# A change to a kernel

A Trainium2 kernel in Tile for eight cores. Each change is traced through the code before it is run; then its result is given, and at the end why.

## The inputs

From the reference program:

~~~python
D_MODEL = 1024
BATCH = 1
SEQ = 256
DEPTH = 2
GRID_W = 64
CTX_LEN = 256
N_MIXERS = 2
HEAD_DIM = 64
N_HEADS = D_MODEL // HEAD_DIM
DECAY_LORA = 64
AAA_LORA = 64
GATE_LORA = 128
CONV_W = 3
N_EXPERTS = 16
N_GROUPS = 4
EXPERTS_PER_GROUP = N_EXPERTS // N_GROUPS
TOP_K = 2
EXPERT_DIM = 512
N_RWKV = (DEPTH + N_MIXERS - 1) // N_MIXERS
N_SCONV = DEPTH // N_MIXERS
RMS_EPS = 1e-6
GN_EPS = 64e-5
L2_EPS = 1e-12
kernel_name = 'hybrid_rwkv7_shortconv_grouped_moe_prefix_dit'
_drawn_inputs = setup_float32
def setup_float32(seed: int = 0) -> dict:
    key = jax.random.key(0)
    ks = iter(jax.random.split(key, 48))
    def nrm(shape, scale):
        return scale * jax.random.normal(next(ks), shape, jnp.float32)
    def uni(shape, lo, hi):
        return jax.random.uniform(next(ks), shape, jnp.float32, lo, hi)
    d, na, nb = D_MODEL, N_RWKV, N_SCONV
    inv = d ** -0.5
    return {
        'x': nrm((BATCH, SEQ, d), 1.0),
        'c': nrm((BATCH, d), 1.0),
        'ctx': nrm((BATCH, CTX_LEN, d), 1.0),
        'c_ctx': nrm((d,), 1.0),
        'ada_w': nrm((DEPTH, d, 6 * d), 0.5 * inv),
        'ada_b': nrm((DEPTH, 6 * d), 0.01),
        'norm_g': 1.0 + nrm((DEPTH, 2, d), 0.02),
        'rw_mu': uni((na, 6, d), 0.0, 1.0),
        'rw_w_rkv': nrm((na, 3, d, d), inv),
        'rw_w0': uni((na, 2, d), -6.0, -1.0),
        'rw_w1': nrm((na, 2, d, DECAY_LORA), inv),
        'rw_w2': nrm((na, 2, DECAY_LORA, d), 0.1 * DECAY_LORA ** -0.5),
        'rw_a0': nrm((na, 2, d), 0.1),
        'rw_a1': nrm((na, 2, d, AAA_LORA), inv),
        'rw_a2': nrm((na, 2, AAA_LORA, d), 0.5 * AAA_LORA ** -0.5),
        'rw_g1': nrm((na, d, GATE_LORA), inv),
        'rw_g2': nrm((na, GATE_LORA, d), GATE_LORA ** -0.5),
        'rw_k_k': 0.85 + nrm((na, d), 0.05),
        'rw_k_a': 1.0 + nrm((na, d), 0.05),
        'rw_r_k': nrm((na, N_HEADS, HEAD_DIM), 0.1),
        'rw_gn_w': 1.0 + nrm((na, d), 0.02),
        'rw_gn_b': nrm((na, d), 0.01),
        'rw_w_o': nrm((na, d, d), inv),
        'sc_w_in': nrm((nb, d, 3 * d), inv),
        'sc_conv': nrm((nb, CONV_W, d), CONV_W ** -0.5),
        'sc_w_out': nrm((nb, d, d), inv),
        'router_w': nrm((d, N_EXPERTS), inv),
        'router_b': nrm((N_EXPERTS,), 0.01),
        'moe_w_gate': nrm((DEPTH, N_EXPERTS, d, EXPERT_DIM), inv),
        'moe_w_up': nrm((DEPTH, N_EXPERTS, d, EXPERT_DIM), inv),
        'moe_w_down': nrm((DEPTH, N_EXPERTS, EXPERT_DIM, d), EXPERT_DIM ** -0.5),
        'final_g': 1.0 + nrm((d,), 0.02),
    }
def setup_float32(seed=0):
    import zlib
    import numpy as np
    out = dict(_drawn_inputs(seed))
    spreads = {}
    factors = {'rw_w1': 8.0,
     'rw_w2': 4.591,
     'rw_r_k': 3.033,
     'rw_gn_w': 11.347,
     'rw_gn_b': 40.907,
     'final_g': 23.84}
    for name, (base, spread) in spreads.items():
        noise = np.random.default_rng([zlib.crc32(name.encode()), seed]).standard_normal(out[name].shape)
        drawn = base * np.exp(spread * noise) if base else spread * noise
        out[name] = __import__('jax').numpy.asarray(drawn.astype(out[name].dtype))
    for name, factor in factors.items():
        out[name] = (out[name] * factor).astype(out[name].dtype)
    return out
def setup_inputs():
    return {k: jnp.asarray(v).astype(jnp.bfloat16) for k, v in setup_float32(0).items()}
~~~

## The kernel

This version passes the check below. Parts that the changes do not touch are left out, as marked.

~~~python
import math
import numpy as np
import ml_dtypes
import concourse.bass as bass
from concourse import mybir
from concourse.kernels.custom_comms.mesh import (
    tile_mesh_allgather_device,
    tile_mesh_alltoall_device,
)
BF = mybir.dt.bfloat16
HF = mybir.dt.float16
F32 = mybir.dt.float32
I32 = mybir.dt.int32
A = mybir.AluOpType
AF = mybir.ActivationFunctionType
AX = mybir.AxisListType
X8 = ("core_a", "core_b", "hbm")
GROUPS = [list(range(8))]
EHALF = math.exp(-0.5)
def input_shard_spec():
    return {
        "rw_w_rkv": (None, None, None, X8),
# ... lines 23 to 51 left out
def _masks():
    p = np.arange(128)[:, None] % 64
    f = np.arange(64)[None, :]
    sl, su, ge, le = (m.astype(np.float32) for m in (f < p, f > p, f >= p, f <= p))
    rows = []
    for ma, mt, mr in ((sl, su, ge), (su, sl, le)):
        rows += [ma] * 4 + [mt] * 4 + [mt] * 4 + [mr] * 4
    return np.concatenate(rows, 1).astype(ml_dtypes.bfloat16)
def bc(ap, n):
    return ap.to_broadcast(list(ap.shape[:-1]) + [n])
def kernel(tc, ins, outs):
    nc = tc.nc
    V, S, T, PO, SY = nc.vector, nc.scalar, nc.tensor, nc.gpsimd, nc.sync
# ... lines 65 to 71 left out
    with tc.sbuf_pool(name="keep", bufs=1) as kp, tc.psum_pool(name="ps", bufs=8) as pp:
        def ps(dt=F32, n=512):
            t = pp.tile([128, n], dt, name="ps", tag="ps")
            return t
        def warm(n, w, x):
            p = ps()
            for _ in range(n):
                T.matmul(p[:, 0:x.shape[-1]], lhsT=w, rhs=x, start=True, stop=True)
# ... lines 80 to 85 left out
        def kview(ap):
            return ap.rearrange("a (k p) -> (a k) p", p=128)
        cb = kp.tile([128, 578], BF, name="cb")
        v0 = kp.tile([16, 128], BF, name="v0")
        S.dma_start(out=v0[0:8, :], in_=kview(ins["c"][:, :]))
        S.dma_start(out=v0[8:16, :], in_=ins["c_ctx"][:].rearrange("(k p) -> k p", p=128))
        ada0 = xp.tile([128, 8, 256], BF, name="ada0")
        xt = xp.tile([128, 4, 1024], BF, name="xt")
# ... lines 94 to 97 left out
        v2 = kp.tile([96, 128], BF, name="v2")
        S.dma_start(out=v2[:], in_=ins["ada_b"][:, :].rearrange("l (t p) -> (l t) p", p=128))
        v1 = kp.tile([80, 128], BF, name="v1")
        S.dma_start(out=v1[0:32, :], in_=ins["norm_g"][:, :, :].rearrange("a b (k p) -> (a b k) p", p=128))
        S.dma_start(out=v1[32:80, :], in_=kview(ins["rw_mu"][0]))
        R_ng, R_mu = 0, 32
        v3 = kp.tile([32, 128], BF, name="v3")
        PO.memset(v3[:], 0.0)
        row = 0
        def vrow(ap2d):
            nonlocal row
            n = ap2d.shape[0]
            PO.dma_start(out=v3[row:row + n, :], in_=ap2d)
            r0 = row
            row += n
            return r0 + 80
        R_w0 = vrow(ins["rw_w0"][0])
        R_a0 = vrow(ins["rw_a0"][0])
        R_kk = vrow(ins["rw_k_k"][:, :])
        R_ka = vrow(ins["rw_k_a"][:, :])
        R_rk = vrow(ins["rw_r_k"][:, :, :].rearrange("a h n -> a (h n)"))
        R_gw = vrow(ins["rw_gn_w"][:, :])
        R_gb = vrow(ins["rw_gn_b"][:, :])
        R_cv = vrow(ins["sc_conv"][0])
        ident = cb[:, 0:128]
        eye64 = cb[:, 384:448]
        hsel = cb[:, 448:450]
        bdones = cb[:, 450:578]
        mb = lambda m, n: m.unsqueeze(1).to_broadcast([128, n, 64])
        xl = ep.tile([128, 8, 4, 66], HF, name="xl")
        xc = ep.tile([128, 8, 258], HF, name="xc")
        for p_ in (0, 65):
            PO.memset(xl[:, :, :, p_:p_ + 1], 0.0)
        for p_ in (0, 257):
            PO.memset(xc[:, :, p_:p_ + 1], 0.0)
        rmask = ep.tile([128, 8, 65], F32, name="rmask")
        PO.memset(rmask[:], 1.0)
        PO.memset(rmask[:, :, 0:1], 0.0)
        lws = []
        for d in range(2):
            lw = ep.tile([128, 8, 65], F32, name=f"lw{d}")
            PO.memset(lw[:, :, 0:1], 0.0)
            lws.append(lw)
        halfb = kp.tile([128, 1], F32, name="halfb")
        PO.memset(halfb[:], -0.5)
        ones = kp.tile([128, 128], BF, name="ones")
        PO.memset(ones[:], 1.0)
        identh = kp.tile([128, 128], HF, name="identh")
        V.tensor_copy(identh[:], ident)
        scT = kp.tile([128, 8, 2], HF, name="scT")
        th = kp.tile([128, 16], F32, name="th")
        p0 = ps(BF, 1024)
        T.transpose(p0[:, 0:16], v0[:], cb[0:16, 0:16])
        S.activation(th[:], p0[:, 0:16], AF.Tanh, scale=0.5)
        V.scalar_tensor_tensor(th[:], th[:], 1.0, p0[:, 0:16], A.add, A.mult)
        V.tensor_scalar(scT[:].rearrange("p k c -> p c k"), th[:].rearrange("p (c k) -> p c k", c=2), 0.5, None, A.mult)
        adab = kp.tile([128, 96], F32, name="adab")
        vt = kp.tile([128, 112], F32, name="vt")
        mods = kp.tile([128, 96], F32, name="mods")
        mods_c = kp.tile([128, 16], F32, name="mods_c")
        hown = kp.tile([128, 8, 32], F32, name="hown")
        G1 = kp.tile([128, 8, 2], F32, name="G1")
        def newton_rsqrt(pool, x, shape, nm):
            y = pool.tile(shape, F32, name=f"nr_y{nm}")
            t = pool.tile(shape, F32, name=f"nr_t{nm}")
            V.tensor_scalar(y[:].bitcast(I32), x.bitcast(I32), -0.5, float(0x5F3759DF), A.mult, A.add)
            for _ in range(2):
                V.scalar_tensor_tensor(t[:], x, -0.5, y[:], A.mult, A.mult)
                V.tensor_tensor(t[:], t[:], y[:], A.mult)
                V.scalar_tensor_tensor(y[:], t[:], 1.5, y[:], A.add, A.mult)
            return y
        win = kp.tile([128, 8, 3, 128], BF, name="win")
        wo = kp.tile([128, 8, 1024], BF, name="wo")
        mw = {}
        MOE_NAMES = ("moe_w_gate", "moe_w_up", "moe_w_down")
        def moe_tiles(pool, l):
            for e in range(2):
                for nm in MOE_NAMES:
                    W = ins[nm][l, e]
                    mw[(l, e, nm)] = pool.tile([128, W.shape[0] // 128, W.shape[1]], BF, name=f"{nm}{l}{e}")
        def load_moe(l, es=(0, 1), names=MOE_NAMES):
            for e in es:
                for nm in names:
                    SY.dma_start(out=mw[(l, e, nm)][:], in_=ins[nm][l, e].rearrange("(k p) n -> p k n", p=128))
        yg = kp.tile([128, 256], HF, name="yg")
        evb = kp.tile([128, 8, 10], F32, name="evb")
        mineb = kp.tile([128, 10], F32, name="mineb")
        if True:
# ... lines 186 to 189 left out
            mine0 = kp.tile([128, 4], F32, name="mine0")
            V.tensor_copy(mine0[:], pm[:, 0:4])
            ev0 = kp.tile([128, 8, 4], F32, name="ev0")
            tile_mesh_allgather_device(tc, ev0[:], mine0[:], "R p f -> S p R f", replica_groups=GROUPS)
            w1 = ep.tile([128, 8, 2, 64], BF, name="w1")
            a1 = ep.tile([128, 8, 2, 64], BF, name="a1")
            g1 = ep.tile([128, 8, 128], BF, name="g1")
            rkv = ep.tile([128, 3, 8, 128], BF, name="rkv")
            for t_ in (w1[:, 0, 0, 0:1], w1[:, 0, 1, 0:1], a1[:, 0, 0, 0:1], a1[:, 0, 1, 0:1], g1[:, 0, 0:1], rkv[:, 0, 0, 0:1], rkv[:, 1, 0, 0:1], rkv[:, 2, 0, 0:1]):
                PO.tensor_copy(t_, ev0[:, 0, 0:1])
            for d in range(2):
                SY.dma_start(out=w1[:, :, d, :], in_=ins["rw_w1"][0, d].rearrange("(k p) n -> p k n", p=128))
# ... lines 202 to 206 left out
            xo = xp.tile([32, 1024], BF, name="xo")
            SY.dma_start(out=xo[:], in_=ins["x"][0][bass.ds(pid * 32, 32), :])
            w2 = rp.tile([128, 128], BF, name="w2")
            SY.dma_start(out=w2[:], in_=ins["rw_w2"][0].rearrange("a r n -> (a r) n"))
            idf = kp.tile([128, 128], F32, name="idf")
            SY.dma_start(out=idf[:], in_=idf_d[:, :])
            a2 = rp.tile([128, 128], BF, name="a2")
            SY.dma_start(out=a2[:], in_=ins["rw_a2"][0].rearrange("a r n -> (a r) n"))
            g2 = rp.tile([128, 128], BF, name="g2")
# ... lines 216 to 223 left out
            muh = kp.tile([128, 48], F32, name="muh")
            mu1 = kp.tile([128, 48], F32, name="mu1")
            V.tensor_scalar(muh[:], mu, 0.5, None, A.mult)
            muF = kp.tile([128, 48], HF, name="muF")
# ... lines 228 to 235 left out
            ssq = kp.tile([128, 4], F32, name="ssq")
            xh = xp.tile([128, 4, 1024], HF, name="xh")
            for t in (0, 2):
                S.activation(xh[:, t, :], xt[:, t, :], AF.Square, accum_out=ssq[:, t:t + 1])
            for t in (1, 3):
                V.scalar_tensor_tensor(xh[:, t, :], xt[:, t, :], 1.0, xt[:, t, :], A.mult, A.mult, accum_out=ssq[:, t:t + 1])
            V.tensor_scalar(ssq[:], ssq[:], 1.0 / 1024, 1e-6, A.mult, A.add)
            rs = newton_rsqrt(kp, ssq[:], [128, 4], "x")
            for t in (0, 1, 2):
                V.tensor_scalar(xh[:, t, :], xt[:, t, :], rs[:, t:t + 1], None, A.mult)
            S.activation(xh[:, 3, :], xt[:, 3, :], AF.Copy, scale=rs[:, 3:4])
            xsl = ep.tile([128, 8, 4, 64], HF, name="xsl")
            xsc = ep.tile([128, 8, 256], HF, name="xsc")
            xno = ep.tile([128, 8, 64], HF, name="xno")
            xso = ep.tile([128, 8, 64], HF, name="xso")
            for k4 in range(2):
# ... lines 252 to 256 left out
                for kk in range(4):
                    k = k4 * 4 + kk
                    V.tensor_scalar(xl[:, k, :, 1:65], pl_[:, kk * 256:kk * 256 + 256].rearrange("p (a b) -> p a b", a=4), G1[:, k, 0:1], mods[:, k:k + 1], A.mult, A.add)
                    S.activation(xc[:, k, 1:257], pc_[:, kk * 256:kk * 256 + 256], AF.Identity, scale=G1[:, k, 1:2], bias=mods_c[:, k:k + 1])
                for sl in (slice(k4 * 4, k4 * 4 + 4),):
                    V.tensor_tensor(xsl[:, sl], xl[:, sl, :, 0:64], xl[:, sl, :, 2:66], A.add)
# ... lines 263 to 268 left out
            mkt = rp.tile([128, 2, 2, 8, 64], BF, name="mkt")
            PO.tensor_copy(mkt[:, 0, 0, 0, 0:1], xsl[:, 0, 0, 0:1])
            SY.dma_start(out=mkt[:].rearrange("p a b c d -> p (a b c d)"), in_=mask_d[:, :])
            mks = [(mkt[:, d, 0].rearrange("p (k j) c -> p k j c", k=2), mkt[:, d, 1]) for d in range(2)]
            xxo = xso
            plo = [ps() for _ in range(3)]
            for i, (wt, mi, n) in enumerate(((w1[:].rearrange("p k a b -> p k (a b)"), 3, 64), (a1[:].rearrange("p k a b -> p k (a b)"), 4, 64), (g1[:], 5, 32))):
                xm = ep.tile([128, 8, n], HF, name=f"xm{i}")
                (PO if mi == 5 else V).tensor_tensor(xm[:], xxo[:, :, 0:n], bc(muF[:, mi * 8:mi * 8 + 8].unsqueeze(2), n), A.mult)
                (PO if mi == 5 else V).tensor_tensor(xm[:], xm[:], xno[:, :, 0:n], A.add)
                for k in range(8):
                    T.matmul(plo[i][:, 0:n], lhsT=wt[:, k], rhs=xm[:, k, :], start=(k == 0), stop=(k == 7))
            lo = kp.tile([128, 160], HF, name="lo")
            S.activation(lo[:, 0:64], plo[0][:, 0:64], AF.Tanh)
            S.activation(lo[:, 128:160], plo[2][:, 0:32], AF.Tanh, scale=0.5)
            V.tensor_copy(lo[:, 64:128], plo[1][:, 0:64])
            evl = rp.tile([128, 8, 160], HF, name="evl")
# ... lines 286 to 291 left out
            moe_tiles(kp, 0)
            ada_v = [mw[(0, 1, "moe_w_gate")][:], mw[(0, 1, "moe_w_up")][:], mw[(0, 1, "moe_w_down")][:].rearrange("p k (b n) -> p (k b) n", n=256)[:, 0:8, :]]
            rwT = kp.tile([128, 8, 16], BF, name="rwT")
            for t_ in [rwT[:, 0, 0:1], wo[:, 0, 0:1], win[:, 0, 0, 0:1], win[:, 0, 1, 0:1], win[:, 0, 2, 0:1]] + [mw[(0, e, nm)][:, 0, 0:1] for e in range(2) for nm in MOE_NAMES]:
                PO.tensor_copy(t_, evl[:, 0, 0:1])
            SY.dma_start(out=ada_v[0], in_=ins["ada_w"][0].rearrange("(k p) n -> p k n", p=128)[:, :, bass.ds(pid * 512 + 2048, 512)])
            for a_, c0, n in ((1, 0, 512), (2, 512, 256)):
# ... lines 299 to 301 left out
            rbB = kp.tile([128, 16], BF, name="rbB")
            SY.dma_start(out=rbB[:], in_=ins["router_b"][:].unsqueeze(0).to_broadcast([128, 16]))
            fgB = kp.tile([128, 256], BF, name="fgB")
            for q in range(4):
                SY.dma_start(out=fgB[32 * q:32 * q + 32, :], in_=ins["final_g"][q * 256:(q + 1) * 256].unsqueeze(0).to_broadcast([32, 256]))
            tri = kp.tile([128, 16], F32, name="tri")
            SY.dma_start(out=tri[:], in_=tri_d[:, :])
            load_moe(0, (0,))
            for s_ in range(3):
                SY.dma_start(out=win[:, :, s_, :], in_=ins["sc_w_in"][0].rearrange("(k p) n -> p k n", p=128)[:, :, bass.ds(pid * 128 + s_ * 1024, 128)])
            sw = {}
            for nm, src, mi in (("k", rkv[:, 1], 1), ("r", rkv[:, 0], 0), ("v", rkv[:, 2], 2)):
                wa = ep.tile([128, 8, 128], HF, name=f"wa_{nm}")
                wb = ep.tile([128, 8, 128], HF, name=f"wb_{nm}")
                for k in range(8):
                    if nm == "r":
                        V.tensor_scalar(wa[:, k], src[:, k], mu1[:, mi * 8 + k:mi * 8 + k + 1], None, A.mult)
                    else:
                        S.activation(wa[:, k], src[:, k], AF.Copy, scale=mu1[:, mi * 8 + k:mi * 8 + k + 1])
                    V.tensor_scalar(wb[:, k], src[:, k], muh[:, mi * 8 + k:mi * 8 + k + 1], None, A.mult)
                sw[nm] = (wa, wb)
            def xrhs(k, lat):
                return (xl[:, k, :, 1:65], xsl[:, k]) if lat else (xc[:, k, 1:257], xsc[:, k])
            def proj(nm, lat, o):
                wa, wb = sw[nm]
                for k in range(8):
                    a_, b_ = xrhs(k, lat)
                    T.matmul(o, lhsT=wa[:, k], rhs=a_, start=(k == 0), stop=False)
                    T.matmul(o, lhsT=wb[:, k], rhs=b_, start=False, stop=(k == 7))
            def proj512(nm):
                p = ps()
                proj(nm, True, p[:, 0:256])
                proj(nm, False, p[:, 256:512])
                return p
            p0 = ps(BF, 1024)
            T.transpose(p0[:, 0:32], v3[:], cb[0:32, 0:32])
            V.tensor_copy(vt[:, 80:112], p0[:, 0:32])
            hb = kp.tile([128, 4], F32, name="hb")
            V.tensor_scalar(hb[:], vt[:, R_w0:R_w0 + 4], 0.5, None, A.mult)
            ka_h = kp.tile([128, 2], F32, name="ka_h")
            V.tensor_scalar(ka_h[:, 0:1], vt[:, R_ka:R_ka + 1], 0.5, None, A.mult)
            V.tensor_scalar(ka_h[:, 1:2], vt[:, R_ka:R_ka + 1], -0.5, 1.0, A.mult, A.add)
            kT = rp.tile([128, 512], HF, name="kT")
            kkr = rp.tile([128, 512], HF, name="kkr")
            rT = rp.tile([128, 256], HF, name="rT")
            vtk = rp.tile([128, 4, 128], HF, name="vtk")
            gT = rp.tile([128, 256], HF, name="gT")
# ... lines 349 to 351 left out
            sqk = le.tile([128, 512], BF, name="sqk")
            S.activation(sqk[:], pk[:], AF.Square, scale=vt[:, R_kk:R_kk + 1])
            V.tensor_scalar(kkr[:], pk[:], vt[:, R_kk:R_kk + 1], None, A.mult)
            pss = ps()
            for j in range(4):
                T.matmul(pss[:, j * 2:j * 2 + 2], lhsT=sqk[:, j * 128:(j + 1) * 128], rhs=hsel, start=True, stop=True)
            nk = le.tile([128, 8], F32, name="nk")
# ... lines 359 to 363 left out
            for d in range(2):
# ... lines 365 to 368 left out
                tz = le.tile([128, 512], F32, name=f"tz{d}")
                S.activation(tz[:], pz[:], AF.Tanh, scale=0.5, bias=hb[:, d:d + 1])
                pz = ps()
                for i, r_ in enumerate(half_(64, d)):
                    T.matmul(pz[:, i * 256:(i + 1) * 256], lhsT=a2[ds_, :], rhs=r_, start=True, stop=True)
                ta = le.tile([128, 512], HF, name=f"ta{d}")
                S.activation(ta[:], pz[:], AF.Tanh, scale=0.5, bias=hb[:, 2 + d:3 + d])
                lw = lws[d]
                V.tensor_scalar(lw[:, :, 1:65], c64(tz[:]), -0.5 * EHALF, -0.5 * EHALF, A.mult, A.add)
                cum = le.tile([128, 8, 65], F32, name=f"cum{d}")
                V.tensor_tensor_scan(cum[:].rearrange("p c t -> p (c t)"), rmask[:].rearrange("p c t -> p (c t)"), lw[:].rearrange("p c t -> p (c t)"), 0.0, A.mult, A.add)
                if d == 1:
                    sfx = le.tile([128, 8, 65], F32, name="sfx")
                    V.tensor_tensor(sfx[:], bc(cum[:, :, 64:65], 65), cum[:], A.subtract)
                    cum = sfx
                ep_ = le.tile([128, 8, 65], F32, name=f"ep{d}")
                S.activation(ep_[:], cum[:], AF.Exp)
                en_ = le.tile([128, 8, 65], F32, name=f"en{d}")
                S.activation(en_[:], cum[:], AF.Exp, scale=-1.0)
                ex, ic = (slice(0, 64), slice(1, 65)) if d == 0 else (slice(1, 65), slice(0, 64))
                ee, ei, en = ep_[:, :, ex], ep_[:, 0:4, ic], en_[:, :, ic]
                Dc = rp.tile([128, 8], F32, name=f"Dc{d}")
                S.activation(Dc[:], cum[:, :, 64] if d == 0 else cum[:, :, 0], AF.Exp)
                am = le.tile([128, 512], HF, name=f"am{d}")
                S.activation(am[:], ta[:], AF.Identity, scale=-0.5, bias=halfb[:])
                S.activation(ta[:], ta[:], AF.Identity, scale=ka_h[:, 0:1], bias=ka_h[:, 1:2])
                dec.append((ee, en, ei, am, ta, Dc))
            pgb = ps()
            T.matmul(pgb[:, 0:1], lhsT=g2[:], rhs=ones[:, 0:1], start=True, stop=True)
            gbh = kp.tile([128, 1], F32, name="gbh")
            S.activation(gbh[:], pgb[:, 0:1], AF.Copy, scale=0.5)
            S.activation(kT[:], pk[:], AF.Copy)
            prg = ps()
            proj("r", True, prg[:, 0:256])
            T.matmul(prg[:, 256:512], lhsT=g2[:], rhs=evl[:, :, 128:160], start=True, stop=True)
            S.activation(rT[:], prg[:, 0:256], AF.Copy)
            S.activation(gT[:], prg[:, 256:512], AF.Identity, scale=0.5, bias=gbh[:])
            pv = ps()
            proj("v", True, pv[:, 0:256])
# ... lines 408 to 411 left out
            kkT = le.tile([128, 512], HF, name="kkT")
# ... lines 413 to 419 left out
            vT = le.tile([128, 512], HF, name="vT")
# ... lines 421 to 430 left out
            for d in range(2):
                ee, en, ei, am, kd, Dc = dec[d]
                al = rp.tile([128, 512], BF, name=f"al{d}")
                V.tensor_tensor(c64(al[:]), c64(kkT[:]), ee, A.mult)
                rt = rp.tile([128, 256], BF, name=f"rt{d}")
                V.tensor_tensor(c64(rt[:]), c64(rT[:]), ei, A.mult)
                E_ = V if d == 0 else PO
                E_.tensor_tensor(am[:], am[:], kkT[:], A.mult)
                bt = rp.tile([128, 512], BF, name=f"bt{d}")
# ... lines 440 to 442 left out
                kt = rp.tile([128, 512], BF, name=f"kt{d}")
                V.tensor_tensor(c64(kt[:]), c64(kd[:]), en, A.mult)
                st.append((al, rt, bt, kt, Dc))
            bz = rp.tile([128, 256], HF, name="bz")
            PO.tensor_tensor(bz[:], kdl[0][:, 0:256], kdl[1][:, 0:256], A.add)
            PO.tensor_tensor(bz[:], bz[:], rT[:], A.mult)
            PO.tensor_scalar(bz[:], bz[:], vt[:, R_rk:R_rk + 1], None, A.mult)
            e1_cm.__exit__(None, None, None)
            ep_cm.__exit__(None, None, None)
            mp1_cm = tc.sbuf_pool(name="moe1", bufs=1, reuse_waits="tile")
            mp1 = mp1_cm.__enter__()
            moe_tiles(mp1, 1)
            load_moe(0, (1,))
            load_moe(1, (0,), MOE_NAMES[:1])
            lc_cm = tc.sbuf_pool(name="chunk", bufs=1, reuse_waits="tile")
            lc = lc_cm.__enter__()
            hs_ = lambda h: slice(h * 64, h * 64 + 64)
            u64 = lambda ap: ap.rearrange("p (u t) -> p u t", t=64)
# ... lines 461 to 463 left out
            def ymm(j, h, hf, lhsT, rhs, last):
                key = hf
                if not pyl_:
                    pyl_.append(pp.tile([128, 512], F32, name="pyl", tag="ps"))
                T.matmul(pyl_[0][hs_(hf), (j * 2 + h) * 64:(j * 2 + h + 1) * 64], lhsT=lhsT, rhs=rhs, start=key not in started, stop=last, skip_group_check=True)
                started.add(key)
            res = [None, None]
            def chunk_dir(d):
                al_, rt, bt, kt, Dc = st[d]
                mk1, mk2 = mks[d]
                Xt = lc.tile([128, 8, 128], HF, name=f"Xt{d}")
                btk = lc.tile([128, 8, 64], BF, name=f"btk{d}")
                ktk = lc.tile([128, 8, 64], BF, name=f"ktk{d}")
                LL = lc.tile([128, 2, 8, 64], HF, name=f"LL{d}")
                KR = lc.tile([128, 2, 8, 64], HF, name=f"KR{d}")
                def tok(*pairs):
                    for src, dst in pairs:
                        pt = ps(BF, 1024)
                        for j in range(4):
                            T.transpose(pt[:, j * 128:(j + 1) * 128], src[:, j * 128:(j + 1) * 128], ident)
                        S.activation(dst[:, :, 0:64].rearrange("p (h j) c -> p j h c", h=2), pt[:, 0:512].rearrange("p (j h c) -> p j h c", j=4, h=2), AF.Copy)
                if d == 0:
                    tok((kt, ktk), (al_, Xt))
                else:
                    tok((al_, Xt))
                pA = [ps() for _ in range(2)]
# ... lines 490 to 501 left out
                if d == 0:
                    tok((bt, btk))
                else:
                    tok((bt, btk), (kt, ktk))
                yield
# ... lines 507 to 520 left out
                LT = lc.tile([128, 8, 2, 64], HF, name=f"LT{d}_0")
                V.tensor_tensor(LT[:, :, 1, :], Lt, mb(eye64, 8), A.add)
                vh = lambda o, u: vtk[o, u % 4, (u // 4) * 64:(u // 4) * 64 + 64]
                def qmm(po, lhs, rhs):
                    for u in range(8):
                        for hf in range(2):
                            o = hs_(hf)
                            T.matmul(po[o, u * 64:u * 64 + 64], lhsT=lhs(o, u), rhs=rhs(o, u), start=True, stop=True)
                def square(L, lt, lv):
                    p1 = ps()
                    qmm(p1, lt, lambda o, u: L[o, u, :])
                    L2 = lc.tile([128, 8, 64], HF, name=f"L{d}_{lv%2}")
                    S.activation(L2[:], u64(p1[:]), AF.Copy)
                    return L2
# ... lines 535 to 538 left out
                if d == 0:
                    S.activation(LT[:, :, 0, :], u64(p2[:]), AF.Copy)
                else:
                    V.tensor_copy(LT[:, :, 0, :], u64(p2[:]))
                L = L2
                for h in range(2):
# ... lines 545 to 548 left out
                    else:
                        kru = lc.tile([128, 512], F32, name=f"kru{h}")
                        S.activation(kru[:], pB[h][:], AF.Copy)
                        PO.tensor_tensor(krf, kru[:], mkf, A.mult)
                yield
                for lv in range(1, 4):
                    L2 = square(L, lambda o, u: LT[o, u, 0, :], lv)
                    LTn = lc.tile([128, 8, 2, 64], HF, name=f"LT{d}_{lv%2}")
                    for half in range(2):
# ... lines 558 to 564 left out
                        if d == 0 or half == 0:
                            S.activation(LTn[:, us, 0, :], p2v[:, :, 0, :], AF.Copy)
                        else:
                            V.tensor_copy(LTn[:, us, 0, :], p2v[:, :, 0, :])
                        V.tensor_tensor(LTn[:, us, 1, :], p2v[:, :, 1, :], LT[:, us, 1, :], A.add)
# ... lines 570 to 575 left out
                    L, LT = L2, LTn
                Tt = LT[:, :, 1, :]
                L2 = square(L, lambda o, u: LT[o, u, 0, :], 4)
                for lv, Lx in ((4, L), (5, L2)):
                    p3 = ps()
                    qmm(p3, lambda o, u: Lx[o, u, :], lambda o, u: Tt[o, u, :])
                    Tn = lc.tile([128, 8, 64], HF, name=f"Tt{d}_{lv%2}x")
# ... lines 583 to 585 left out
                PQ = lc.tile([128, 8, 128], HF, name=f"PQ{d}")
                for half in range(2):
# ... lines 588 to 594 left out
                    if half == 0:
                        V.tensor_copy(PQ[:, half * 4:half * 4 + 4, :], pqv)
                    else:
                        S.activation(PQ[:, half * 4:half * 4 + 4, :], pqv, AF.Copy)
                yield
                pMH = [ps() for _ in range(2)]
                pR = [ps() for _ in range(2)]
                for j in range(4):
                    for kind in range(4):
                        for h in range(2):
                            for hf in range(2):
                                o, u = hs_(hf), h * 4 + j
                                js, js2 = slice(j * 64, j * 64 + 64), slice(256 + j * 64, 320 + j * 64)
                                if kind == 0:
                                    T.matmul(pMH[hf][hs_(h), js], lhsT=PQ[o, u, 0:64], rhs=btk[o, u, :], start=(j == 0), stop=False, skip_group_check=True)
                                elif kind < 3 and 2 * j + hf == (3 if d == 0 else 0):
                                    pass
                                elif kind == 1:
# ... lines 613 to 617 left out
                MT = lc.tile([128, 4, 2, 64], BF, name=f"MT{d}")
                RT = lc.tile([128, 2, 2, 64], HF, name=f"RT{d}")
# ... lines 620 to 627 left out
            while gens:
                rnd += 1
                if rnd == 6:
# ... lines 631 to 633 left out
                    bonus = rp.tile([128, 4], F32, name="bonus")
# ... lines 635 to 641 left out
            ysb = lc.tile([128, 4, 64], F32, name="ysb")
            bst = lc.tile([128, 4, 6], F32, name="bst")
            mv = lc.tile([128, 4, 2], F32, name="mv")
            def local(w):
                j, h = w // 2, w % 2
                u = h * 4 + j
                for d in range(2):
                    KR, PQ = res[d][4:6]
                    for hf in range(2):
                        o = hs_(hf)
                        ymm(j, h, hf, KR[o, h, 4 + j, :], PQ[o, u, 64:128], False)
                        ymm(j, h, hf, KR[o, h, 6 + j, :], vtk[o, j, h * 64:h * 64 + 64], d == 1)
            def base(w):
                V.scalar_tensor_tensor(ysb[:, w, :], vtk[:, w // 2, (w % 2) * 64:(w % 2) * 64 + 64], bonus[:, w:w + 1], pyl_[0][:, w * 64:w * 64 + 64], A.mult, A.add)
            pyS = [ps() for _ in range(2)]
            sst = set()
            def yst(d, c):
                j, hf = c // 2, c % 2
                for h in range(2):
                    o_ = pyS[h][hs_(hf), j * 64:j * 64 + 64]
                    T.matmul(o_, lhsT=res[d][2][hs_(h), j, hf, :], rhs=states[(d, c)][hs_(h), :], start=(h, hf) not in sst, stop=False, skip_group_check=True)
                    sst.add((h, hf))
                    T.matmul(o_, lhsT=st[d][1][hs_(h), c * 64:c * 64 + 64], rhs=states[(d, c)][hs_(h), :], start=False, stop=True, skip_group_check=True)
            for step in range(7):
                for d in range(2):
                    MT, pMH, RT, Dc = res[d][0:4]
                    order = [4, 5, 6, 7, 0, 1, 2, 3] if d == 0 else [7, 6, 5, 4, 3, 2, 1, 0]
                    c = order[step]
                    j, hf = c // 2, c % 2
                    pcs = slice(256 + j * 64, 320 + j * 64)
                    Sn = lc.tile([128, 64], HF, name=f"S{d}_{step}")
                    if step > 0:
                        So = states[(d, c)]
                        for h in range(2):
                            T.matmul(pMH[hf][hs_(h), pcs], lhsT=identh[hs_(h), hs_(h)], rhs=So[hs_(h), :], start=False, stop=False, skip_group_check=True)
                            T.matmul(pMH[hf][hs_(h), pcs], lhsT=MT[hs_(h), j, hf, :], rhs=So[hs_(h), :], start=False, stop=True, skip_group_check=True)
                    if d == 0:
                        V.tensor_scalar(Sn[:], pMH[hf][:, pcs], Dc[:, c:c + 1], None, A.mult)
                    else:
                        S.activation(Sn[:], pMH[hf][:, pcs], AF.Copy, scale=Dc[:, c:c + 1])
                    states[(d, order[step + 1])] = Sn
                    if step > 3:
                        yst(d, order[step])
                if 0 < step < 5:
                    local(step - 1)
                if step > 4:
                    base(2 * step - 10)
                    base(2 * step - 9)
            yst(0, 3)
            yst(1, 0)
            yv = ysb[:].rearrange("p (j h) c -> p h j c", h=2)
            for h in range(2):
                V.tensor_tensor(yv[:, h], yv[:, h], pyS[h][:, 0:128].rearrange("p (j c) -> p j c", j=2), A.add)
            for u in (0, 2, 1, 3):
                V.bn_stats(bst[:, u, :], ysb[:, u, :])
                V.bn_aggr(mv[:, u, :], bst[:, u, :])
            vv = lc.tile([128, 4], F32, name="vv")
            V.tensor_scalar(vv[:], mv[:, :, 1], 64e-5, None, A.add)
            V.reciprocal(vv[:], vv[:])
            V.tensor_tensor(ysb[:], ysb[:], bc(mv[:, :, 0:1], 64), A.subtract)
            rr_ = lc.tile([128, 4], F32, name="rr_")
            S.activation(rr_[:], vv[:], AF.Sqrt)
            yn = lc.tile([128, 4, 64], HF, name="yn")
            for j in range(2):
                V.tensor_tensor(yn[:, 2 * j:2 * j + 2, :], ysb[:, 2 * j:2 * j + 2, :], bc(rr_[:, 2 * j:2 * j + 2].unsqueeze(2), 64), A.mult)
            ygf = lc.tile([128, 256], HF, name="ygf")
            for j in range(2):
                pt = ps(HF, 1024)
                js = slice(j * 128, (j + 1) * 128)
                T.transpose(pt[:, 0:128], yn[:, 2 * j:2 * j + 2, :], identh[:])
                S.activation(ygf[:, js], pt[:, 0:128], AF.Identity, scale=vt[:, R_gw:R_gw + 1], bias=vt[:, R_gb:R_gb + 1])
                V.tensor_tensor(yg[:, js], ygf[:, js], gT[:, js], A.mult)
            lc_cm.__exit__(None, None, None)
        with tc.sbuf_pool(name="p2", bufs=1) as qp, tc.sbuf_pool(name="p2b", bufs=2) as qb:
            PO.tensor_tensor(mods[:, 16:48].rearrange("p (r t) -> p r t", t=4), evb[:, :, 0:4], adab[:, 16:48].rearrange("p (r t) -> p r t", t=4), A.add)
            PO.tensor_tensor(mods[:, 48:96].rearrange("p (r t) -> p r t", t=6), evb[:, :, 4:10], adab[:, 48:96].rearrange("p (r t) -> p r t", t=6), A.add)
            GG = kp.tile([128, 3, 8], F32, name="GG")
            ng = vt[:, R_ng:R_ng + 32]
            for i, (sc, g_) in enumerate(((32, 8), (56, 16), (80, 24))):
                PO.tensor_scalar(GG[:, i, :], mods[:, sc:sc + 8], 1.0, None, A.add)
                PO.tensor_tensor(GG[:, i, :], GG[:, i, :], ng[:, g_:g_ + 8], A.mult)
            SH = (24, 48, 72)
            wout = qp.tile([128, 8, 1024], BF, name="wout")
            up = qp.tile([128, 4, 66], HF, name="up")
            PO.memset(up[:], 0.0)
            cdg = qp.tile([128, 3, 128], HF, name="cdg")
            for i in range(3):
                PO.tensor_scalar(cdg[:, i, :], ident, vt[:, R_cv + i:R_cv + i + 1], None, A.mult)
            class Norm:
                def __init__(self, gi=None):
                    self.gi = gi
                    self.sq = qb.tile([128, 8, 32], BF, name="sq")
                    self.t0 = qb.tile([128, 8, 32], F32, name="t0")
                    self.pn = ps()
                def piece(self, k0, k1):
                    S.activation(self.sq[:, k0:k1, :], hown[:, k0:k1, :], AF.Square)
                    for k in range(k0, k1):
                        T.matmul(self.pn[:, 0:32], lhsT=ones[:], rhs=self.sq[:, k, :], start=(k == 0), stop=(k == 7))
                    if self.gi is not None:
                        V.tensor_tensor(self.t0[:, k0:k1, :], hown[:, k0:k1, :], bc(GG[:, self.gi, k0:k1].unsqueeze(2), 32), A.mult)
                def rstd(self):
                    v_ = qb.tile([128, 32], F32, name="nv_")
                    V.tensor_scalar(v_[:], self.pn[:, 0:32], 1.0 / 1024, 1e-6, A.mult, A.add)
                    V.reciprocal(v_[:], v_[:])
                    S.activation(v_[:], v_[:], AF.Sqrt)
                    return v_
                def gather(self, nw=12):
                    i, t0 = self.gi, self.t0
                    r_ = self.rstd()
                    warm(nw, self.sq[:, 4:8, :], wo[:, 0, 0:512])
                    mine = qb.tile([128, 8, 32], HF, name="hmine")
                    for E_, k0, k1 in ((V, 0, 5), (PO, 5, 8)):
                        n = k1 - k0
                        E_.tensor_tensor(t0[:, k0:k1, :], t0[:, k0:k1, :], r_[:].unsqueeze(1).to_broadcast([128, n, 32]), A.mult)
                        E_.tensor_tensor(mine[:, k0:k1, :], t0[:, k0:k1, :], bc(mods[:, SH[i] + k0:SH[i] + k1].unsqueeze(2), 32), A.add)
                    ev = qb.tile([128, 8, 256], HF, name="ev")
                    tile_mesh_allgather_device(tc, ev[:], mine[:].rearrange("p k t -> p (k t)"), "R p f -> S p R f", replica_groups=GROUPS)
                    return [ev[:, :, k * 32:(k + 1) * 32] for k in range(8)]
            def router_logits(hn):
                pl = ps()
                for k in range(8):
                    T.matmul(pl[0:16, 0:256], lhsT=rwT[:, k, :], rhs=hn[k], start=(k == 0), stop=(k == 7))
                lt = qb.tile([16, 256], F32, name="r_lt")
                S.activation(lt[:], pl[0:16, 0:256], AF.Copy)
                return lt
            def router(lt):
                pl = ps()
                for t in range(2):
                    T.transpose(pl[:, t * 16:t * 16 + 16], lt[:, t * 128:(t + 1) * 128], idf[0:16, 0:16])
                s = qb.tile([128, 32], F32, name="r_s")
                V.tensor_scalar(s[:], pl[:, 0:32], -1.0, 80.0, A.mult, A.min)
                S.activation(s[:], s[:], AF.Exp)
                V.tensor_scalar(s[:], s[:], 1.0, None, A.add)
                V.reciprocal(s[:], s[:])
                sel = qb.tile([128, 8, 4], F32, name="r_sel")
                V.tensor_tensor(sel[:].rearrange("p (t g) e -> p t (g e)", t=2), s[:].rearrange("p (t x) -> p t x", t=2), rbB[:].unsqueeze(1).to_broadcast([128, 2, 16]), A.add)
                def ranks(v, n, nm):
                    vi = v.unsqueeze(2).to_broadcast([128, n, 4, 4])
                    vj = bc(v.unsqueeze(3), 4)
                    g_ = qb.tile([128, n, 4, 4], F32, name=f"rk_g{nm}")
                    e_ = qb.tile([128, n, 4, 4], F32, name=f"rk_e{nm}")
                    V.tensor_tensor(g_[:], vi, vj, A.is_gt)
                    V.tensor_tensor(e_[:], vi, vj, A.is_equal)
                    V.tensor_tensor(e_[:], e_[:], tri[:].rearrange("p (a b) -> p a b", a=4).unsqueeze(1).to_broadcast([128, n, 4, 4]), A.mult)
                    V.tensor_tensor(g_[:], g_[:], e_[:], A.add)
                    rk = qb.tile([128, n, 4], F32, name=f"rk_r{nm}")
                    V.tensor_reduce(rk[:], g_[:], AX.X, A.add)
                    return rk
                rk = ranks(sel[:], 8, "e")
                m2 = qb.tile([128, 8, 4], F32, name="r_m2")
                V.tensor_scalar(m2[:], rk[:], 1.5, None, A.is_lt)
                sm = qb.tile([128, 8, 4], F32, name="r_sm")
                V.tensor_tensor(sm[:], sel[:], m2[:], A.mult)
                gs = qb.tile([128, 2, 4], F32, name="r_gs")
# ... lines 796 to 799 left out
                gate = qb.tile([128, 2, 16], F32, name="r_gate")
                V.tensor_tensor(gate[:].rearrange("p t x -> p (t x)"), m2[:].rearrange("p g e -> p (g e)"), s[:], A.mult)
                den = qb.tile([128, 2], F32, name="r_den")
                V.tensor_reduce(den[:], gate[:], AX.X, A.add)
                V.reciprocal(den[:], den[:])
                cw = qb.tile([128, 2, 2], HF, name="r_cw")
                for t in range(2):
                    V.tensor_scalar(cw[:, t, :], gate[:, t, bass.ds(pid * 2, 2)], den[:, t:t + 1], 0.5, A.mult, A.mult)
                return cw
            def spread(cw):
                pcb = ps()
                for e in range(2):
                    for t in range(2):
                        T.matmul(pcb[:, e * 256 + t * 128:e * 256 + (t + 1) * 128], lhsT=cw[:, t, e:e + 1].to_broadcast([128, 128]), rhs=ident, start=True, stop=True)
                cwb = qb.tile([128, 2, 256], HF, name="cwb")
                V.tensor_copy(cwb[:].rearrange("p a b -> p (a b)"), pcb[:])
                return cwb
            he = qp.tile([128, 8, 256], HF, name="he")
            parts = [qp.tile([128, 8, n, 32], HF, name=f"part{n}") for n in (6, 2)]
            recvs = [qp.tile([128, 8, n * 32], HF, name=f"rec{n}") for n in (6, 2)]
            def moe(l, hn, norm):
                lt = cw = cwb = None
                pend = []
                for e in range(2):
                    wg, wu = mw[(l, e, "moe_w_gate")], mw[(l, e, "moe_w_up")]
                    for m in range(4):
                        pgu = ps()
                        for k in range(8):
                            T.matmul(pgu[:, 0:256], lhsT=wg[:, k, m * 128:(m + 1) * 128], rhs=hn[k], start=(k == 0), stop=(k == 7))
                        for k in range(8):
                            T.matmul(pgu[:, 256:512], lhsT=wu[:, k, m * 128:(m + 1) * 128], rhs=hn[k], start=(k == 0), stop=(k == 7))
                        if e == 0 and m == 0:
                            lt = router_logits(hn)
                        if e == 0 and m == 1:
                            cw = router(lt)
                        tt = qb.tile([128, 256], F32, name="tt")
                        S.activation(tt[:], pgu[:, 0:256], AF.Tanh, scale=0.5)
                        V.scalar_tensor_tensor(tt[:], tt[:], 1.0, pgu[:, 0:256], A.add, A.mult)
                        if cwb is None:
                            V.tensor_tensor(he[:, e * 4 + m, :], tt[:], pgu[:, 256:512], A.mult)
                            pend.append(m)
                        else:
                            V.tensor_tensor(tt[:], tt[:], pgu[:, 256:512], A.mult)
                            V.tensor_tensor(he[:, e * 4 + m, :], tt[:], cwb[:, e, :], A.mult)
                        if e == 1 and m == 1:
                            cwb = spread(cw)
                            V.tensor_tensor(he[:, 4:6, :], he[:, 4:6, :], cwb[:, 1:2, :].to_broadcast([128, 2, 256]), A.mult)
                            V.tensor_tensor(he[:, 0:4, :], he[:, 0:4, :], cwb[:, 0:1, :].to_broadcast([128, 4, 256]), A.mult)
                gt2 = 40 + 48 * l
                recs = []
                for k0, k1 in ((0, 6), (6, 8)):
                    nk_ = k1 - k0
                    part = parts[k0 // 6]
                    for n in range(k0, k1):
                        po = ps()
                        for i in range(8):
                            wd = mw[(l, i // 4, "moe_w_down")]
                            T.matmul(po[:, 0:256], lhsT=wd[:, i % 4, n * 128:(n + 1) * 128], rhs=he[:, i, :], start=(i == 0), stop=(i == 7))
                        src = po[:, 0:256].rearrange("p (s t) -> p s t", s=8)
                        if n % 2 == 0:
                            S.activation(part[:, :, n - k0, :], src, AF.Copy, scale=mods[:, gt2 + n:gt2 + n + 1])
                        else:
                            V.tensor_scalar(part[:, :, n - k0, :], src, mods[:, gt2 + n:gt2 + n + 1], None, A.mult)
                    rec = recvs[k0 // 6]
                    tile_mesh_alltoall_device(tc, rec[:], part[:].rearrange("p s n t -> p s (n t)"), replica_groups=GROUPS)
                    recs.append((k0, k1, rec))
                for k0, k1, rec in recs:
                    nk_ = k1 - k0
                    pr = ps()
                    for r in range(8):
                        T.matmul(pr[:, 0:nk_ * 32], lhsT=identh[:], rhs=rec[:, r, :], start=(r == 0), stop=(r == 7))
                    V.tensor_tensor(hown[:, k0:k1, :], pr[:, 0:nk_ * 32].rearrange("p (k t) -> p k t", k=nk_), hown[:, k0:k1, :], A.add)
                    norm.piece(k0, k1)
            def outproj(src, w, gt, norm, late=None):
                al = qb.tile([128, 8, 32], HF, name="al")
                tile_mesh_alltoall_device(tc, al[:], src.rearrange("p (s t) -> p s t", s=8), replica_groups=GROUPS)
                if late:
                    late(al[:, 0, 0:1])
                for n4 in range(4):
                    po = ps()
                    for n in (2 * n4, 2 * n4 + 1):
                        for k in range(8):
                            T.matmul(po[:, (n % 2) * 32:(n % 2) * 32 + 32], lhsT=w[:, k, n * 128:(n + 1) * 128], rhs=al[:, k, :], start=(k == 0), stop=(k == 7))
                    for n in (2 * n4, 2 * n4 + 1):
                        V.scalar_tensor_tensor(hown[:, n, :], po[:, (n % 2) * 32:(n % 2) * 32 + 32], mods[:, gt + n:gt + n + 1], hown[:, n, :], A.mult, A.add)
                    norm.piece(2 * n4, 2 * n4 + 2)
            nm_ = Norm(0)
            def late(x):
                for nm in MOE_NAMES[1:]:
                    PO.tensor_copy(mw[(1, 0, nm)][:, 0, 0:1], x)
                load_moe(1, (0,), MOE_NAMES[1:])
            outproj(yg[:], wo, 16, nm_, late)
            hn = nm_.gather()
            for t_ in [mw[(1, 1, nm)][:, 0, 0:1] for nm in MOE_NAMES] + [wout[:, 0, 0:1]]:
                PO.tensor_copy(t_, hn[0][:, 0, 0:1])
            load_moe(1, (1,))
            SY.dma_start(out=wout[:], in_=ins["sc_w_out"][0].rearrange("(k p) n -> p k n", p=128))
            nm_ = Norm(1)
            moe(0, hn, nm_)
            hn = nm_.gather(16)
            p3 = [ps() for _ in range(3)]
            for s_ in (0, 2, 1):
                for k in range(8):
                    T.matmul(p3[s_][:, 0:256], lhsT=win[:, k, s_, :], rhs=hn[k], start=(k == 0), stop=(k == 7))
            bg = qp.tile([128, 256], F32, name="bg")
            S.activation(bg[:], p3[0][:, 0:256], AF.Copy)
            xin = qp.tile([128, 256], F32, name="xin")
            S.activation(xin[:], p3[2][:, 0:256], AF.Copy)
            r4 = lambda ap: ap.rearrange("p (a b) -> p a b", a=4)
            V.tensor_tensor(up[:, :, 1:65], r4(p3[1][:, 0:256]), r4(xin[:]), A.mult)
            pcv = ps()
            for i in range(3):
                T.matmul(pcv[:, 0:256], lhsT=cdg[:, i, :], rhs=up[:, :, i:i + 64], start=(i == 0), stop=(i == 2))
            cz = qp.tile([128, 256], HF, name="cz")
            V.tensor_tensor(cz[:], pcv[:, 0:256], bg[:], A.mult)
            nm_ = Norm(2)
            outproj(cz[:], wout, 64, nm_)
            nf = Norm()
            moe(1, nm_.gather(), nf)
            r_ = nf.rstd()
            yf = qp.tile([128, 8, 32], HF, name="yf")
            V.tensor_tensor(yf[:], hown[:], r_[:].unsqueeze(1).to_broadcast([128, 8, 32]), A.mult)
            pt = ps(HF, 1024)
            for k in range(8):
                T.transpose(pt[(k // 2) * 32:(k // 2) * 32 + 32, (k % 2) * 128:(k % 2) * 128 + 128], yf[:, k, :], identh[:])
            om = qp.tile([128, 256], BF, name="om")
            V.tensor_tensor(om[:], pt[:, 0:256], fgB[:], A.mult)
            oa = qp.tile([128, 8, 256], BF, name="oa")
# ... lines 928 to 933 left out
~~~

## The check

Each version is built for the chip and then run in the instruction-level simulator with its race detector on. The run must end, and the outputs must be finite and agree with the reference within bounds. A version can fail by a data race, a semaphore race, a deadlock, NaN or inf, wrong values, a read of memory that it has not written, or a refusal by the build. The simulator fills memory that was never written with NaN and refuses most reads of bytes that still belong to an earlier tile. Tile gives a tile its slot at its first write; tiles of one tag take their slots in the order in which the code first writes them, while other ready work may be reordered; a deadlock over slots is found when the kernel is built. The race detector takes semaphore waits and drains, with what follows from them, as order. Queue order serves between TensorE's matmuls and transposes, except in the row-tile case below; on another engine it does not order a compute instruction's write after an earlier compute instruction's read, whatever the distance. It also counts as data races, when nothing orders them, two engines on one PSUM bank and 32-partition quadrant, reads included; two matmuls from different row tiles of one tiling mode into one bank and quadrant; and two Pool instructions in which different Q7 cores both read or both write the same 16 partitions, the cores being counted from each operand's start partition. A wait on an engine's compute instruction covers its earlier compute instructions. Most reads of SBUF or PSUM bytes last written under another tensor's name are refused, padding included.

## Change 1, to the kernel above

~~~diff
--- before.py
+++ after.py
@@ -742,8 +742,7 @@
                 def rstd(self):
                     v_ = qb.tile([128, 32], F32, name="nv_")
                     V.tensor_scalar(v_[:], self.pn[:, 0:32], 1.0 / 1024, 1e-6, A.mult, A.add)
-                    V.reciprocal(v_[:], v_[:])
-                    S.activation(v_[:], v_[:], AF.Sqrt)
+                    PO.tensor_scalar(v_[:], v_[:], -0.5, None, A.pow)
                     return v_
                 def gather(self, nw=12):
                     i, t0 = self.gi, self.t0
@@ -882,16 +881,17 @@
                             T.matmul(po[:, (n % 2) * 32:(n % 2) * 32 + 32], lhsT=w[:, k, n * 128:(n + 1) * 128], rhs=al[:, k, :], start=(k == 0), stop=(k == 7))
                     for n in (2 * n4, 2 * n4 + 1):
                         V.scalar_tensor_tensor(hown[:, n, :], po[:, (n % 2) * 32:(n % 2) * 32 + 32], mods[:, gt + n:gt + n + 1], hown[:, n, :], A.mult, A.add)
-                    norm.piece(2 * n4, 2 * n4 + 2)
+                for k0 in (0, 4, 6):
+                    norm.piece(k0, 4 if k0 == 0 else k0 + 2)
             nm_ = Norm(0)
             def late(x):
-                for nm in MOE_NAMES[1:]:
-                    PO.tensor_copy(mw[(1, 0, nm)][:, 0, 0:1], x)
-                load_moe(1, (0,), MOE_NAMES[1:])
+                PO.tensor_copy(mw[(1, 0, MOE_NAMES[1])][:, 0, 0:1], x)
+                load_moe(1, (0,), MOE_NAMES[1:2])
             outproj(yg[:], wo, 16, nm_, late)
             hn = nm_.gather()
-            for t_ in [mw[(1, 1, nm)][:, 0, 0:1] for nm in MOE_NAMES] + [wout[:, 0, 0:1]]:
+            for t_ in [mw[(1, 0, MOE_NAMES[2])][:, 0, 0:1]] + [mw[(1, 1, nm)][:, 0, 0:1] for nm in MOE_NAMES] + [wout[:, 0, 0:1]]:
                 PO.tensor_copy(t_, hn[0][:, 0, 0:1])
+            load_moe(1, (0,), MOE_NAMES[2:])
             load_moe(1, (1,))
             SY.dma_start(out=wout[:], in_=ins["sc_w_out"][0].rearrange("(k p) n -> p k n", p=128))
             nm_ = Norm(1)
~~~

### Trace

1. The hunks, in order.
 - Hunk 1: `Norm.rstd` replaces `V.reciprocal` plus the `AF.Sqrt` activation by `PO.tensor_scalar(v_[:], v_[:], -0.5, None, A.pow)`. It touches `nv_`, [128,32] F32, in `qb` (bufs=2).
 - Hunk 2: `outproj` moves `norm.piece` out of the `n4` loop and calls it three times. It touches `sq`, `t0`, `pn` (tag `ps`, 8 banks), `hown` and `GG`.
 - Hunk 3: `late` now seeds and loads only `MOE_NAMES[1]`.
 - Hunk 4: after the first gather, the list gains the seed of `mw[(1,0,"moe_w_down")]`, followed by `load_moe(1, (0,), MOE_NAMES[2:])`.

2. Hunk 1, values. `V.tensor_scalar(v_[:], self.pn[:, 0:32], 1.0 / 1024, 1e-6, A.mult, A.add)` gives m = mean square + 1e-6. The old pair gave sqrt(1/m); the new line gives m^(-0.5), which is the same quantity. Could the base be zero or negative, so that pow yields NaN or inf? `sq` holds squares, and `ones` sums them in fp32, so m is at least 1e-6 and the result is at most 1000. The scalar None leaves a single operation, as in the existing `PO.tensor_scalar(GG[:, i, :], ..., 1.0, None, A.add)`. The values agree.

3. Hunk 1, legality. The Trainium skill's PSUM page states that GpSimd has no PSUM access. Does the Pool line touch PSUM? No: `pn` is read by the V line, and the Pool operands are both `v_`, an SBUF tile from `qb`. Dtype is F32 on both sides, with 128 partitions starting at 0. Pow is an elementwise ALU operation with an fp32 immediate. The Trainium skill does not say which engines accept pow, so a small build risk stays open here. No printed line contradicts it.

4. Hunk 1, order. Writer V, then Pool in place, then readers: V for k 0..5, `PO.tensor_tensor(t0[:, 5:8, :], ..., r_[:]...)` for 5..8, and V again in the final `yf` line. V to Pool and Pool to V are cross-engine read-after-write pairs on tracked tile bytes, so each receives a semaphore wait. Pool to Pool: do different Q7 cores touch the same 16 partitions? Both instructions start at partition 0 with 128 partitions, so core k serves 16k..16k+15 in each. The tracked dependency also covers the read-after-write. The element-for-element in-place operation has identical input and output patterns.

5. Hunk 1, removed waits. The S activation used to be the last writer of `v_`, so V and Pool consumers waited on S, which also covered S's earlier squares. Does anything else lean on that? `warm(nw, self.sq[:, 4:8, :], ...)` reads `sq` on T and has its own dependency on the S squares. V's read of `pn` waits for the k=7 matmul, which itself follows the squares. The next write of a `sq` slot, with two slots, depends on the T readers of that tile. Each pair carries its own edge, so the removed wait was not load-bearing. Slot reuse of `nv_`: rstd is called four times (Norm 0, 1, 2 and final); the third takes slot 0, released after the V and Pool readers of the first gather.

6. Hunk 2, indices. k0=0 gives piece(0,4); k0=4 gives piece(4,6); k0=6 gives piece(6,8). Together they cover 0..7 once each. Inside, `start=(k == 0)` fires only at k=0 in the first and `stop=(k == 7)` only in the last, so one accumulation group of eight matmuls remains. The bank of `pn` belongs only to that tile; no other first matmul can clear its bits.

7. Hunk 2, data. piece(0,4) reads `hown[:, 0:4]`, `GG[:, gi, 0:4]`. Those `hown` columns are updated in place by V at n=0..3, now all earlier in code. Trip n4=0 writes n=0,1; n4=2 writes 4,5; n4=3 writes 6,7, and then the first piece starts. Each square follows its update as a tracked read-after-write from V to S. For `t0`, V writes after V's `hown` update; Tile supplies that wait as well. `gi` is 0 for the first outproj and 2 for the second, both within `GG`'s three rows. `t0` has columns 0..7 all written before gather multiplies 0:5 and 5:8.

8. Hunk 2, PSUM slots. Previously the first writes went po0, pn, po1, po2, po3. Now they go po0, po1, po2, po3, pn. Can pn wait for a slot held by something that waits for pn? Each po is released after its two V reads, and those need only `al`, `w`, `mods` and `hown`. With 8 slots, at most five tiles are involved. The next tile, warm's `p`, is written after pn in code; it needs a sixth at most. `moe` still calls `norm.piece(k0, k1)` with (0,6) and (6,8), unaltered. No cycle forms.

9. Hunk 2, collisions. T writes pn while V may still read po3: these are two live tiles, each padded to its own bank, so no bank is shared. The rhs `self.sq[:, k, :]` is BF 128 by 32 and lhsT `ones` is BF, unchanged. The `warm` input `sq[:, 4:8, :]` is written by the second and third pieces, before gather.

10. Hunk 3. `MOE_NAMES[1:2]` is the one-element tuple ("moe_w_up",), so the loop in `load_moe` does not iterate over characters. The gate tile (1,0) was loaded earlier by `load_moe(1, (0,), MOE_NAMES[:1])`; up is loaded here. The seed copy writes one BF element from `al[:, 0, 0:1]`, then the whole-tile DMA overwrites it, a tracked write-after-write from Pool to DMA.

11. Hunk 4. `MOE_NAMES[2:]` is ("moe_w_down",). Who writes `mw[(1,0,"moe_w_down")]` before its first read? The seed copy from `hn[0][:, 0, 0:1]`, then the SY DMA fills [128,4,1024] in full from a 512 by 1024 source. Its reader is `wd[:, i % 4, ...]` for i=0..3 inside `moe(1, ...)`, after `moe(0)`. All six layer-1 tiles are loaded exactly once: gate0 early, up0 in late, down0 here, and the three of expert 1 by `load_moe(1, (1,))`.

12. Slot question for the moved tile: its first write moves after the first gather. Tiles (1,1,*) in the same `mp1` pool already take their first write in that same list, and each has a distinct name tag with bufs=1. `late` is not passed in the second outproj, so its seed of `moe_w_up` runs once. No tile in `mp1` is shared with down0, so the later first write frees or blocks no neighbour. The source `hn[0]` is `ev`'s first 32 columns, complete when the gather's wait passes; the Pool copy is one more reader before `ev`'s slot turns over.

13. SY queue: the down load now stands ahead of `load_moe(1, (1,))` and `wout`, behind the seed of its own tile. Its wait needs the Pool copy, which needs the gather's arrival, which needs no later SY load: gather inputs are `hown`, `GG` and `mods`. A core blocked there therefore cannot hold up its peers' gather. This is the same prerequisite that the following SY loads have, and it resolves.

14. Weighing. No ordering, coverage or slot fault follows from the steps. The riskiest new access is the Pool `A.pow` over `v_`; its order is closed by the tracked V write `V.tensor_scalar(v_[:], self.pn[:, 0:32], ...)` and its domain by the 1e-6 term. What remains is acceptance of pow on that engine, a build refusal if anything. The forecast is that the version passes.

Verdict before the run: it passes the check (chance of passing: 85 in 100).

### Result

The version was refused by the build.

~~~text
AssertionError: tensor_scalar on nc.gpsimd: op0=pow and op1=bypass must each be one of bypass, add, subtract, mult, max, min, is_equal, is_gt, is_ge, is_le, is_lt, the Pool engine's TENSOR_SCALAR op set (neuron-cc: NCC_IXCG966 "Instruction engine check failed (Pool)"; a bit-vector op pair is a Vector-engine-only form there, NCC_IBIR766). not_equal and the bit-vector ops run on nc.vector.tensor_scalar; divide, pow, mod and abs_max on neither engine's tensor_scalar
~~~

## Trying a fix

The message refuses a `tensor_scalar` on `nc.gpsimd` with op0=pow and op1=bypass. That is `PO.tensor_scalar(v_[:], v_[:], -0.5, None, A.pow)` in `Norm.rstd`, added by change 1: the scalar None leaves the second operation as bypass, and pow is outside the Pool set. Steps 3 and 14 left this acceptance open and then forecast a pass. The message also excludes pow from the Vector engine's `tensor_scalar`, so changing the engine is no cure. A repair has to supply m^(-0.5) from accepted operations, still without the ScalarE `Sqrt` that the change removed. `newton_rsqrt`, already used on `ssq`, does this with mult and add on V. Its two scratch tiles go in `qp`, which holds one slot per name against two in `qb`. No other printed line uses pow.

~~~diff
--- before.py
+++ after.py
@@ -743,6 +743,5 @@
                     v_ = qb.tile([128, 32], F32, name="nv_")
                     V.tensor_scalar(v_[:], self.pn[:, 0:32], 1.0 / 1024, 1e-6, A.mult, A.add)
-                    PO.tensor_scalar(v_[:], v_[:], -0.5, None, A.pow)
-                    return v_
+                    return newton_rsqrt(qp, v_[:], [128, 32], "n")
                 def gather(self, nw=12):
                     i, t0 = self.gi, self.t0
~~~

Every operation in `newton_rsqrt` already builds for `ssq`, and two rounds bring the relative error to about 5e-6 before the fp16 rounding. The base stays at least 1e-6. The two F32 tiles of 32 columns add 256 bytes per partition in all; likely there is room, though left-out lines decide the total. Each reuse of their single slots waits only for earlier readers. The moved pieces and loads meet the check for the first time, but show no cycle. Chance of passing: 88 in 100.

The patched version passed the check.

The run confirms that the patched version builds and passes; it was not run on a chip. The patch cures the fault for the check: `newton_rsqrt` needs neither pow nor a `Sqrt` activation. It gives up the change's move of this step to Pool, since seven V instructions now do it. The forecast's "likely there is room" was a guess at left-out lines, which the build bore out. The moved pieces and loads were run only together, never one by one.

## Why change 1 failed

The builder keeps a fixed set of operations for a Pool `tensor_scalar`, and both operations of the instruction must belong to it. It tests this while the kernel is being built, so the SBUF operands, the fp32 dtype, the order and the positive base cannot help. The rule comes from the message alone. Before the change the code needed no such operation: `V.reciprocal` and an `AF.Sqrt` activation produced the same quantity.

On a chip. The build refuses this version, so no program exists and nothing reaches a chip.

The trace in hindsight. The wrong step is 3. It reached the deciding question, wrote that "a small build risk stays open here", and carried acceptance forward with "No printed line contradicts it" and the assumption "Pow is an elementwise ALU operation". Step 14 named a refusal as the remaining risk but forecast a pass.

The printed kernel held evidence, though no proof. Its printed Pool `tensor_scalar` calls use only `A.add` and `A.mult`. Every inverse square root in the printed lines avoids pow: `newton_rsqrt` spends a bit trick and two Newton rounds on it, and the old `rstd` and the group norm use `V.reciprocal` with `AF.Sqrt`. Such detours around a plain m^(-0.5) hint that the operation is unavailable.

Step 2 holds: the values would have agreed. Step 8 holds too: the old `piece(0, 2)` did write `pn` after po0, and the new order forms no cycle. The patched version keeps hunks 2 to 4 as they were and passed, so the refusal hid no fault of theirs; the order of the Pool instruction in hunk 1 was never run.

To carry over. When a change gives a Pool `tensor_scalar` an ALU operation that the passing kernel never uses there, compare it with the set the builder accepts (bypass, add, subtract, mult, max, min and the five comparisons); pow is refused there and, by the message, on Vector's `tensor_scalar` too.
